# Two transformer blocks with feed-forward, neighborhood and window attention, mixers, experts

A Trainium2 kernel in Tile, and a series of changes to it. Each change is traced through the code, then its result is given.

The first block runs feed-forward, attention and feed-forward twice, with neighborhood attention in the first layer and window attention in the second; the second block runs mixers and experts. Dense products multiply high and low F32R halves with `mm3` and accumulate in PSUM banks that `bank` hands out by role, one tag per bank. Each attention projects queries, keys and values from `uh` and `ul`, then per head pair runs scores, softmax, transposes and the product with the values. `take` copies early pair outputs into `kept` and splits them into `uh` and `ul` only once no projection needs the old contents, after which `close_attention` uses the same two tiles as operand of the output projection. The framework tracks reads and writes of every tile in program order and generates the semaphores, so the order of the written lines decides which contents a read sees.

## The inputs

The reference program's inputs, by name, type and shape:

~~~text
x: float32 [1, 256, 1024]
c: float32 [1, 1024]
ctx: float32 [1, 256, 1024]
c_ctx: float32 [1024]
w_mod: float32 [2, 1024, 9216]
b_mod: float32 [2, 9216]
ln_g: float32 [2, 3, 1024]
ln_b: float32 [2, 3, 1024]
ffn_w_in: float32 [2, 2, 1024, 5632]
ffn_w_out: float32 [2, 2, 2816, 1024]
na_w_qkv: float32 [1, 1024, 3072]
na_w_o: float32 [1, 1024, 1024]
na_rpb: float32 [1, 16, 15, 31]
wa_w_qkv: float32 [1, 1024, 1536]
wa_w_o: float32 [1, 1024, 1024]
wa_sinks: float32 [1, 16]
c_2: float32 [1, 1024]
ctx_2: float32 [1, 256, 1024]
c_ctx_2: float32 [1024]
w_ada_2: float32 [2, 1024, 6144]
b_ada_2: float32 [2, 6144]
w_in_2: float32 [2, 1024, 1216]
sgu_norm_2: float32 [2, 256]
w_sgu_2: float32 [2, 4, 128, 128]
b_sgu_2: float32 [2, 4, 128]
q_lora_norm_2: float32 [2, 256]
w_uq_2: float32 [2, 256, 768]
kv_lora_norm_2: float32 [2, 128]
w_ukv_2: float32 [2, 128, 1024]
q_norm_2: float32 [2, 192]
k_norm_2: float32 [2, 192]
w_out_2: float32 [2, 1024, 1024]
w_router_2: float32 [2, 1024, 16]
w_gate_2: float32 [2, 16, 1024, 512]
w_up_2: float32 [2, 16, 1024, 512]
w_down_2: float32 [2, 16, 512, 1024]
~~~

## The kernel

This version passes the check below. Parts that the changes do not touch are left out, as marked.

~~~python
from contextlib import ExitStack
import numpy as np
import concourse.bacc as bacc
import concourse.bass as bass
import concourse.tile as tile
from concourse import mybir
from concourse.bass_utils import run_bass_kernel_spmd
F32 = mybir.dt.float32
F32R = mybir.dt.float32r
AF = mybir.ActivationFunctionType
ALU = mybir.AluOpType
AX = mybir.AxisListType.X
P = 128
D = 1024
KT = D // P
NT = 512
HALF = 256
FT = 22
FH = FT // 2
ALPHA = 4.0 ** 0.25
LN_EPS = 1e-5
RMS_EPS = 1e-6
NEG = -1e30
LOWEST = -3e38
QK_SCALE = 192.0 ** -0.5
BLK1 = [(0, l, c) for l in range(2) for c in range(9)]
BLK2 = [(1, l, c) for l in range(2) for c in range(6)]
CHUNKS = BLK1 + BLK2
CI = {c: i for i, c in enumerate(CHUNKS)}
PE_CHUNKS = [(0, 0, 0), (0, 0, 1)]
DV_CHUNKS = [c for c in CHUNKS if c not in PE_CHUNKS]
FILLS = [(56, 72), (64, 32)]
# ... lines 33 to 37 left out
def is_gate(ch):
    b, l, c = ch
    return c % 3 == 2
def constants():
    f = np.float32
    out = {"ident": np.eye(P, dtype=f)}
    inv = 10000.0 ** (-np.arange(16, dtype=f) / f(16))
    t = np.arange(256)
    rows, cols = (t // 64).astype(f), (t % 64).astype(f)
    ar = rows[:, None] * inv[None, :]
    ac = cols[:, None] * inv[None, :]
    cos64 = np.concatenate([np.cos(ar), np.cos(ar), np.cos(ac), np.cos(ac)], 1)
    sin64 = np.concatenate([np.sin(ar), np.sin(ar), np.sin(ac), np.sin(ac)], 1)
    out["ropeT"] = np.stack(
        [np.tile(cos64.T, (2, 1)), np.tile(sin64.T, (2, 1))], 1
    ).astype(f)
    rot = np.zeros((P, P), f)
    for base in range(0, P, 32):
        for i in range(16):
            rot[base + 16 + i, base + i] = -1.0
            rot[base + i, base + 16 + i] = 1.0
    out["rot"] = rot
    q = np.arange(256)
    wm = np.where(np.abs(q[:, None] - q[None, :]) <= 128, 0.0, NEG).astype(f)
    out["wamask"] = np.ascontiguousarray(wm.reshape(2, P, 256).transpose(1, 0, 2))
    cr = np.stack([np.cos(ar), np.cos(ac)], 1)
    sr = np.stack([np.sin(ar), np.sin(ac)], 1)
    rm = np.stack([cr, sr], 1).reshape(2, P, 2, 2, 16).transpose(1, 0, 2, 3, 4)
    out["ropeM"] = np.ascontiguousarray(rm).astype(f)
    ang = 2.0 * np.pi * (np.outer(t, t) % 256) / 256.0
    cs = np.stack([np.cos(ang), np.sin(ang)], 0).reshape(2, 2, P, 256)
    out["dftn"] = np.ascontiguousarray(cs.transpose(2, 0, 1, 3)).astype(f)
    d = np.arange(64)
    ang = 2.0 * np.pi * (np.outer(d, d) % 64) / 64.0
    cd = np.zeros((P, 2, P))
    for g in range(2):
        s = slice(64 * g, 64 * g + 64)
        cd[s, 0, s] = np.cos(ang) / 128.0
        cd[s, 1, s] = -np.sin(ang) / 128.0
    out["dftd"] = cd.astype(f)
    out["upper"] = np.triu(np.ones((P, P), f), 1)
    out["iota"] = np.tile(np.arange(32, dtype=f), (P, 1))
    own = np.zeros((P, 4, 16), f)
    for p in range(P):
        for g in range(4):
            own[p, g, 4 * g + p // 32] = 1.0
    out["own"] = own
    return out
def lay_out(a):
    c = np.ascontiguousarray
    def kmajor(w):
        k = w.shape[-2] // P
        w = w.reshape(*w.shape[:-2], k, P, w.shape[-1])
        return np.swapaxes(w, -3, -2)
    def halves(w):
        w = kmajor(w)
        w = w.reshape(*w.shape[:-1], 2, 512)
        return c(np.moveaxis(w, -2, -4))
    o = {}
# ... lines 97 to 123 left out
    w = a["na_w_qkv"][0]
    qk = w[:, : 2 * D].reshape(KT, P, 2, KT, P)
    o["naqk"] = c(qk.transpose(3, 1, 2, 0, 4)).reshape(KT, P, 2 * KT * P)
    o["nav"] = halves(w[:, 2 * D :])
    o["nao"] = halves(a["na_w_o"][0])
# ... lines 129 to 131 left out
    ok = (ck[None] >= start[:, None]) & (ck[None] < start[:, None] + 16)
    off = np.clip(ck[None] - cq[:, None], -15, 15) + 15
    rp = a["na_rpb"][0][:, 4:11][:, :, off]
    rp = np.where(ok[None, None], rp, np.float32(NEG))
    o["nabias"] = c(rp.transpose(2, 0, 1, 3))
# ... lines 137 to 172 left out
    o["mdn"] = c(w.transpose(0, 1, 6, 3, 5, 4, 2, 7))
    o.update(constants())
    return o
def build(nc, tc, a, out, es):
    V, S, G, T = nc.vector, nc.scalar, nc.gpsimd, nc.tensor
    uid = [0]
    def nm(s):
        uid[0] += 1
        return f"{s}_{uid[0]}"
    def pool(name, stack=es, space=None):
        kw = {"space": space} if space else {}
        return stack.enter_context(tc.tile_pool(name=name, bufs=1, **kw))
    cst = pool("cst")
    per = pool("per")
    dn, fb = [None], [None]
    ps = pool("ps", space=bass.MemoryType.PSUM)
    dr = pool("dr", space=bass.MemoryType.DRAM)
    roles = {}
    turn = {}
    def set_banks(**kw):
        roles.clear()
        roles.update(kw)
    def bank(role):
        ids = roles[role]
        i = turn[role] = (turn.get(role, -1) + 1) % len(ids)
        return ps.tile([P, 512], F32, tag=f"p{ids[i]}", name=nm("p" + role))
    FFN_BANKS = dict(B=(0, 1, 2, 3), A=(4, 5, 6, 7), U0=(4, 5), U1=(6, 7), U2=(0, 1), G=(4, 5), U=(6, 7))
    ATT_BANKS = dict(
        L=(0, 1, 2, 3), B=(0, 1), R=(0, 1), T=(2, 3), A=(4, 5, 6, 7), S=(4, 5, 6), O=(7,),
        U0=(4, 5), U1=(6, 7),
    )
    MIX_BANKS = dict(U0=(4, 5, 6, 7), U1=(4, 5, 6, 7), A=(0, 1, 2, 3), B=(4, 5, 6, 7), H=(4, 5), T=(6, 7), S=(0, 1, 2, 3), O=(4, 5))
    EXP_BANKS = dict(A=(4, 5, 6, 7), B=(0, 1, 2, 3))
    set_banks(**FFN_BANKS)
    def const(name, shape=None, src=None):
        src = a[name] if src is None else src
        t = cst.tile(list(shape or src.shape), F32, name=nm(name))
        nc.sync.dma_start(t, src)
        return t
    def mm3(o, lh, ll, rh, rl, start, stop):
        T.matmul(o, lh, rh, start=start, stop=False)
        T.matmul(o, lh, rl, start=False, stop=False)
        T.matmul(o, ll, rh, start=False, stop=stop)
    last_dve = [None]
    ccol = const("ccol")
    ident = const("ident")
    bmod = const("bmod")
    x = [per.tile([P, D], F32, name=f"x{t}") for t in range(4)]
    mc = cst.tile([P, len(CHUNKS), 2, KT], F32, name="mc")
    def row():
        return dn[0].tile([P, D], F32, tag="raw", bufs=6, name=nm("raw"))
    def raw(src, shape):
        t = row()
        n = int(np.prod(shape))
        v = t[:, :n]
        if len(shape) == 2:
            v = v.rearrange("p (a b) -> p a b", b=shape[1])
        nc.sync.dma_start(v, src)
        return v
    def first_operand():
        new_u()
        uh, ul = uh_ul
        sc = cst.tile([P, 2, KT], F32, tag="affs", bufs=2, name=nm("affs"))
        tags = ["modw", "modw", "modw", "lnr0", "lnr1"]
        bufs = {"modw": 3, "lnr0": 1, "lnr1": 1}
        def modulation(j):
            b = bank("G")[:, :HALF]
            for hf in range(2):
                tag = tags[(2 * j + hf) % 5]
                w = fb[0].tile([P, 4, HALF], F32, tag=tag, bufs=bufs[tag], name=nm("wm"))
                load = nc.sync.dma_start(
                    w.rearrange("p a b -> p (a b)"), a["wmodp"][j, :, hf * D : hf * D + D]
                )
# ... lines 246 to 250 left out
            if j == 0:
                for t in range(4):
                    nc.sync.dma_start(x[t], a["xin"][t * P : (t + 1) * P])
            sb = dn[0].tile([P, 512], F32, tag="rt", bufs=2, name=nm("pes"))[:, :HALF]
            V.tensor_copy(sb, b)
            tb = bank("G")[:, :HALF]
            for i in range(2):
                T.transpose(tb[:, i * P : i * P + P], sb[:, i * P : i * P + P], ident)
            m = mc[:, 0:2, :, j]
            tv = tb.rearrange("p (i q v) -> p i v q", i=2, q=4)[:, :, 0:2]
            V.tensor_reduce(m, tv, AX, ALU.add)
            V.tensor_tensor(m, m, bmod[:, 0:2, j, None].to_broadcast([P, 2, 2]), ALU.add)
            V.tensor_scalar(sc[:, :, j], mc[:, 1, :, j], 1.0, None, ALU.add)
            return load
        def operand(j):
# ... lines 266 to 268 left out
            u32 = dn[0].tile([P, 2, HALF], F32, tag="u32", bufs=2, name=nm("u32"))
            for v in range(2):
                S.activation(
                    u32[:, v], ub[:, v * HALF : v * HALF + HALF], AF.Identity,
                    scale=sc[:, v, j : j + 1], bias=mc[:, 0, v, j : j + 1],
                )
            flat = u32.rearrange("p v c -> p (v c)")
            V.tensor_copy(uh[:, j], flat)
            V.tensor_tensor(ul[:, j], flat, uh[:, j].bitcast(F32), ALU.subtract)
        modulation(0)
        operand(0)
# ... lines 280 to 288 left out
    def dense(stack):
        dn[0] = pool(nm("dn"), stack)
# ... lines 291 to 294 left out
    silc = fb[0].tile([P, KT, 32], F32, name="silc")
    V.memset(silc, 0.0)
    S.activation(silc[:, :, 0:2], ccol[:, :, 0:2], AF.Silu)
    halfneg = cst.tile([P, 8], F32, name="halfneg")
    last_dve[0] = V.memset(halfneg, -0.5)
    lncol = const("lncol")
    zeros = cst.tile([P, HALF], F32, name="zeros")
    V.memset(zeros, 0.0)
    cb = {}
    def cond_rows(b):
        for v in range(2):
            t = fb[0].tile([P, D], F32, tag=f"cb{v}", name=nm("cb"))
# ... lines 307 to 309 left out
    def filler():
        done_rows = set()
        for ch in DV_CHUNKS:
# ... lines 313 to 317 left out
            for j in range(KT):
                w = fb[0].tile([P, D], F32, tag="modw", bufs=3, name=nm("modw"))
                nc.sync.dma_start(w, src[:, j])
                with tc.issue_after(last_dve[0].ins):
                    for v in chunk_variants(ch):
                        junk = fb[0].tile([P, D], mybir.dt.bfloat16, tag="junk", name=nm("junk"))
# ... lines 324 to 349 left out
        def __init__(self, total, steps):
            self.total, self.steps, self.at, self.n = total, steps, 0, 0
# ... lines 352 to 362 left out
    def mcol(ch, v, k):
        return mc[:, CI[ch], v, k : k + 1]
    def gate_row(ch, v):
        need(ch)
        tb = bank("B")
        T.transpose(tb[:KT, :P], mc[:, CI[ch], v], ident)
        sb = per.tile([KT, P], F32, tag="grs", bufs=2, name=nm("grs"))
        V.tensor_copy(sb, tb[:KT, :P])
        scr = dr.tile([KT, P], F32, name=nm("gscr"))
        G.dma_start(scr, sb)
        g = per.tile([P, D], F32, tag=f"gate{v}", name=nm("gate"))
        G.dma_start(
            g, scr.rearrange("(o a) b -> o (a b)", o=1).to_broadcast([P, D])
        )
        return g
    def split(src):
        shape = list(src.shape[1:])
        n = int(np.prod(shape))
        hi = dn[0].tile([P, 1024], F32R, tag="wh", bufs=4, name=nm("wh"))[:, :n]
        lo = dn[0].tile([P, 1024], F32R, tag="wl", bufs=4, name=nm("wl"))[:, :n]
        if len(shape) == 2:
            hi = hi.rearrange("p (a b) -> p a b", b=shape[1])
            lo = lo.rearrange("p (a b) -> p a b", b=shape[1])
        S.activation(hi, src, AF.Copy)
        last_dve[0] = V.tensor_tensor(lo, src, hi.bitcast(F32), ALU.subtract)
        return hi, lo
    uh_ul = [None, None]
    def new_u():
        uh_ul[0] = dn[0].tile([P, KT, NT], F32R, tag="uh", name=nm("uh"))
        uh_ul[1] = dn[0].tile([P, KT, NT], F32R, tag="ul", name=nm("ul"))
    def to_u(src, v, sc, sh, uh, ul, role=None):
        c0 = v * HALF
        c1 = c0 + HALF
        for kk in range(KT // 2):
# ... lines 397 to 405 left out
            u32 = dn[0].tile([P, 2, HALF], F32, tag="u32", bufs=2, name=nm("u32"))
# ... lines 407 to 416 left out
    def ffn_affine(b, l, c_sh, ln=None):
        sc = cst.tile([P, 2, KT], F32, tag="affs", bufs=2, name=nm("affs"))
        sh = cst.tile([P, 2, KT], F32, tag="affh", bufs=2, name=nm("affh"))
# ... lines 420 to 429 left out
    def project(units, lhs, toks, evac, tag="A", tail=1, each=None, between=None):
        units = list(units)
        banks = {}
        toks = list(toks)
        pairs = [toks[i : i + 2] for i in range(0, len(toks), 2)]
        n_head = max(0, len(units) - tail)
        def run(i, w, ks, ts):
            wh, wl = w
            n = wh.shape[-1]
            for t in ts:
                if i == 0:
                    banks[t] = bank(tag)
                for kk, k in enumerate(ks):
                    lh, ll = lhs(k, t)
                    mm3(
                        banks[t][:, :n],
                        lh,
                        ll,
                        wh[:, kk],
                        wl[:, kk],
                        start=(i == 0 and kk == 0),
                        stop=(i == len(units) - 1 and kk == len(ks) - 1),
                    )
                if i == len(units) - 1:
                    evac(t, banks[t][:, :n])
        for i in range(n_head):
            w, ks = units[i]()
            run(i, w, ks, toks)
            if each:
                each()
        last = [units[i]() for i in range(n_head, len(units))]
        for j, ts in enumerate(pairs):
            if j and between:
                between()
            for i, (w, ks) in enumerate(last):
                run(n_head + i, w, ks, ts)
    def wunits(src, nk, per_split):
        n = int(src.shape[-1])
        def unit(s0, s1):
            return lambda: (split(raw(src[:, s0:s1], (s1 - s0, n))), range(s0, s1))
        return [unit(s0, min(nk, s0 + per_split)) for s0 in range(0, nk, per_split)]
    def residual(gates, coef, alpha, dh):
        def evac(t, y):
            sl = slice(dh * 512, dh * 512 + 512)
            tmp = dn[0].tile([P, 512], F32, tag="rt", bufs=2, name=nm("rt"))
            V.scalar_tensor_tensor(tmp, y, coef, gates[t // 2][:, sl], ALU.mult, ALU.mult)
            if alpha is None:
                G.tensor_tensor(x[t][:, sl], x[t][:, sl], tmp, ALU.add)
            else:
                V.scalar_tensor_tensor(
                    x[t][:, sl], x[t][:, sl], alpha, tmp, ALU.mult, ALU.add
                )
        return evac
    def ln_tile(t, st):
        mv = per.tile([P, 2], F32, tag="mv", bufs=4, name=nm("mv"))
# ... lines 485 to 489 left out
    def stats(t, dh, st):
        V.bn_stats(st[:, dh], x[t][:, dh * 512 : dh * 512 + 512])
    def ln_rows(ln):
        r = []
        for j in range(2):
            t = fb[0].tile([P, D], F32, tag=f"lnr{j}", name=nm("lnr"))
# ... lines 496 to 498 left out
    def ln_finish(t, rows, eng=G):
        eng.tensor_tensor(x[t], x[t], rows[0], ALU.mult)
        eng.tensor_tensor(x[t], x[t], rows[1], ALU.add)
# ... lines 502 to 505 left out
        def part(v):
            roots = [ln_tile(t, sts[t]) for t in (2 * v, 2 * v + 1)]
            to_u(x, v, sc, sh, uh, ul)
            return roots[-1]
# ... lines 510 to 515 left out
    def ffn(l, j, toks, rest, fills, beside=None):
# ... lines 517 to 521 left out
        with ExitStack() as st:
            gp = pool(nm("gp"), st)
            sts = {t: per.tile([P, 2, 6], F32, tag="st", bufs=8, name=nm("st")) for t in toks}
            c_sh = 0 if j == 0 else 6
            gates = None
            for fh in range(2):
# ... lines 528 to 541 left out
                def finish(f):
                    pa, pv = accs.pop(f)
                    sa = gp.tile([P, NT], F32, tag="sa", bufs=2, name=nm("sa"))
                    S.activation(sa[:, :n], pa[:, :n], AF.Silu)
                    V.tensor_tensor(sa[:, :n], sa[:, :n], pv[:, :n], ALU.mult)
                    gh = gp.tile([P, NT], F32R, tag="gh", bufs=FH, name=nm("gh"))
                    gl = gp.tile([P, NT], F32R, tag="gl", bufs=FH, name=nm("gl"))
                    S.activation(gh[:, :n], sa[:, :n], AF.Copy)
                    V.tensor_tensor(gl[:, :n], sa[:, :n], gh[:, :n].bitcast(F32), ALU.subtract)
                    gts[f % FH] = (gh, gl)
                def weights(f):
# ... lines 553 to 556 left out
                fs = list(range(fh * FH, fh * FH + FH))
                if fh == 0 and rest is None:
                    blocks = first_operand()
                    next(blocks)
# ... lines 561 to 571 left out
                    for f in ws:
                        finish(f)
                    with tc.issue_after(load.ins):
                        early[fs[2]] = weights(fs[2])
                    fs = fs[2:]
                elif fh == 0:
                    lead = []
                    for f in fs[:2]:
                        ws = weights(f)
                        accs[f] = (bank("B"), bank("B"))
                        for i in range(2):
                            part(f, ws[i], accs[f][i], slice(0, HALF))
                        lead.append((f, ws))
                    rest()
                    for f, ws in lead:
                        if nv == 2:
                            for i in range(2):
                                part(f, ws[i], accs[f][i], slice(HALF, NT))
                        finish(f)
                    fs = fs[2:]
                for f in fs:
# ... lines 593 to 595 left out
                    for i in range(2):
                        part(f, ws[i], accs[f][i], slice(0, n))
                    finish(f)
                if gates is None:
                    gates = {v: gate_row((0, l, c_sh + 2), v) for v in range(nv)}
                for dh in range(2):
                    if fh and dh and beside:
                        beside()
                    res = residual(gates, 0.5, ALPHA if fh == 0 else None, dh)
                    def evac(t, y):
                        res(t, y)
                        if fh == 1:
                            stats(t, dh, sts[t])
                    project(
# ... lines 610 to 612 left out
                        evac,
                        tail=4 if fh and dh else 1,
                        each=lambda: pace(1),
                    )
        return sts
    mix_affine = [None]
    ctx_env = dict(locals())
    with first:
        first_block(ctx_env)
    second_block(ctx_env)
class Env:
    def __init__(self, d):
        self.__dict__.update(d)
def first_block(env):
    e = Env(env)
    nc, a, V, S, G, T, nm, bank, per = e.nc, e.a, e.V, e.S, e.G, e.T, e.nm, e.bank, e.per
    x = e.x
    e.nprob = {512: 6, 256: 4}
    rest = None
    for l in range(2):
        sts = e.ffn(l, 0, range(4), rest, FILLS[l][0])
        e.set_banks(**e.ATT_BANKS)
        rest = e.ln_close(l, 3 * l, range(4), sts, 3)
        if l == 0:
            sts = neighborhood(e, rest)
        else:
            sts = window(e, rest)
        e.set_banks(**e.FFN_BANKS)
        toks = range(4) if l == 0 else range(2)
        rest = e.ln_close(l, 3 * l + 1, toks, sts, 6)
        sts = e.ffn(l, 1, toks, rest, FILLS[l][1], (lambda: second_context(e)) if l else None)
        if l == 0:
            rest = e.ln_close(1, 2, toks, sts, 0)
    while e.fill():
        pass
    rows = []
    for j in range(2):
        rows.append(e.row())
        nc.scalar.dma_start(rows[j], a["lnrow"][5, j].partition_broadcast(P))
    for t in range(2):
        e.ln_tile(t, sts[t])
        e.ln_finish(t, rows, V)
# ... lines 655 to 660 left out
def softmax_rows(e, pool, rows, sinks=None, scale=1.0):
    V, S, nm, per = e.V, e.S, e.nm, e.per
    n = len(rows)
    st = per.tile([P, 5, n], F32, tag="sm", bufs=6, name=nm("sm"))
    outs = []
    for i, (s, bias) in enumerate(rows):
        w = int(s.shape[-1])
        p = pool.tile(
            [P, w], F32, tag=f"prob{w}", bufs=e.nprob[w], name=nm("prob")
        )
        m = st[:, 0, i : i + 1]
        if bias is not None:
            half = st[:, 4, i : i + 1]
            V.tensor_tensor_reduce(
                out=p[:, HALF:], in0=s[:, HALF:], in1=e.zeros, scale=1.0,
                scalar=LOWEST if sinks is None else sinks[i],
                op0=ALU.add, op1=ALU.max, accum_out=half,
            )
            V.tensor_tensor_reduce(
                out=p[:, :HALF], in0=s[:, :HALF], in1=bias, scale=1.0, scalar=half,
                op0=ALU.add, op1=ALU.max, accum_out=m,
            )
        else:
            V.tensor_reduce(m, s, AX, ALU.max)
        outs.append(p)
    V.tensor_scalar(st[:, 1], st[:, 0], -scale, None, ALU.mult)
    for i, ((s, bias), p) in enumerate(zip(rows, outs)):
        S.activation(p, s if bias is None else p, AF.Exp, bias=st[:, 1, i : i + 1],
                     scale=scale, accum_out=st[:, 3, i : i + 1])
    if sinks is not None:
        for i in range(n):
            V.tensor_tensor(st[:, 2, i : i + 1], sinks[i], st[:, 1, i : i + 1], ALU.add)
        S.activation(st[:, 2], st[:, 2], AF.Exp)
        V.tensor_tensor(st[:, 3], st[:, 3], st[:, 2], ALU.add)
    V.reciprocal(st[:, 3], st[:, 3])
    for i, p in enumerate(outs):
        V.tensor_scalar(p, p, st[:, 3, i : i + 1], None, ALU.mult)
    return outs
def transpose_probs(e, pt, outs, nkb):
    V, S, T = e.V, e.S, e.T
    for qt, p in enumerate(outs):
        b = e.bank("T").rearrange("p (a b) -> p a b", a=4)
        for kb in range(nkb):
            T.transpose(b[:, kb], p[:, kb * P : kb * P + P], e.ident)
        cp = V.tensor_copy if qt == 0 else S.copy
        cp(pt[:, :, qt * P : qt * P + P], b[:, :nkb])
ROWS = [slice(0, 64), slice(64, 128)]
def head_parts(e, pool, src, tag, scale, keys, bufs=1):
    V, S, nm = e.V, e.S, e.nm
    n = int(src.shape[-1])
    def tile(i):
        return pool.tile([P, n], F32R, tag=f"{tag}{i}", bufs=bufs, name=nm("hp"))
    hi = [tile(j) for j in range(2)]
    lo = tile(2) if keys else None
    for j in range(2):
        r, o = ROWS[j], ROWS[1 - j]
        S.activation(hi[j][r], src[r], AF.Copy, scale=scale)
        h = hi[j][r].bitcast(F32)
        if keys:
            V.tensor_copy(hi[j][o], hi[j][r])
            V.tensor_tensor(lo[r], src[r], h, ALU.subtract)
        else:
            V.scalar_tensor_tensor(hi[j][o], src[r], scale, h, ALU.mult, ALU.subtract)
    return hi, lo
def attend_rows(e, pool, q, k, bias, sinks, with_ctx):
    T = e.T
    kh, kl = k
    def dot(b, j, qc, kc):
        r = ROWS[j]
        T.matmul(b, q[j][:, qc], kh[j][:, kc], start=True, stop=False)
        T.matmul(b, q[j][r, qc], kl[r, kc], start=False, stop=True)
    lat, sk = [], []
    for j in range(2):
        for qt in range(2):
            b = e.bank("S")
            dot(b, j, slice(qt * P, qt * P + P), slice(0, NT))
            lat.append((b, bias(j, qt)))
            sk.append(sinks(j) if sinks else None)
    jobs = [(softmax_rows(e, pool, lat, sk if sinks else None), 0, 4)]
    if with_ctx:
        ctx = []
        for j in range(2):
            b = e.bank("S").rearrange("p (a b) -> p a b", a=2)
            for qt in range(2):
                c0 = HALF + qt * P
                dot(b[:, qt], j, slice(c0, c0 + P), slice(HALF, NT))
                ctx.append((b[:, qt], None))
        jobs.append((softmax_rows(e, pool, ctx), 2, 2))
    return jobs
def attend_values(e, jobs, v, vcol, o):
    T = e.T
    rs = ROWS
    for outs, k0, nkb in jobs:
        pts = []
        for j in range(2):
            pt = e.fb[0].tile([P, 4, HALF], F32, tag="modw", bufs=3, name=e.nm("pt"))
            transpose_probs(e, pt[:, :nkb], outs[2 * j : 2 * j + 2], nkb)
            pts.append(pt)
        c = slice(0, HALF) if k0 == 0 else slice(HALF, NT)
        for kb in range(nkb):
            for j in range(2):
                T.matmul(
                    o[rs[j], c], v[k0 + kb][:, vcol(j)], pts[j][:, kb],
                    start=kb == 0, stop=kb == nkb - 1, tile_position=(0, 64 * j),
                )
def head_outputs(e, pool, n):
    oh, ol = e.uh_ul
    kept = pool.tile([P, KT - 1, n], F32, name=e.nm("kept"))
    def split(k, o):
        e.S.activation(oh[:, k, :n], o, AF.Copy)
        e.V.tensor_tensor(ol[:, k, :n], o, oh[:, k, :n].bitcast(F32), ALU.subtract)
    def take(k, o):
        if k >= KT - 1:
            split(k, o)
            return
        e.V.tensor_copy(kept[:, k], o)
        if k == KT - 2:
            for i in range(KT - 1):
                split(i, kept[:, i])
    return take
def neighborhood(e, rest):
    nc, a, V, S, G, T, nm, per = e.nc, e.a, e.V, e.S, e.G, e.T, e.nm, e.per
    uh, ul = e.uh_ul
    with ExitStack() as st:
        pool = e.pool(nm("na"), st)
        take = head_outputs(e, pool, NT)
        def lhs(k, t):
            return uh[:, k, t * P : t * P + P], ul[:, k, t * P : t * P + P]
        def values(dh):
            v = [pool.tile([P, 512], F32, tag=f"v{t}", name=nm("v")) for t in range(4)]
            e.project(
                e.wunits(a["nav"][dh], KT, 2), lhs, range(4),
                lambda t, y: S.copy(v[t], y),
            )
            return v
        vals, qks, rows = {}, {}, {}
        def qk_weights(hp):
            return [
                e.split(e.raw(a["naqk"][hp, :, i * D : (i + 1) * D], (KT, P)))
                for i in range(2)
            ]
        def products(b, w, c):
            for k in range(KT):
                e.mm3(b[:, c], w[0][:, k], w[1][:, k], uh[:, k, c], ul[:, k, c],
                      k == 0, k == KT - 1)
        def close_qk(hp, bs):
            q = head_parts(e, pool, bs[0], "q", 0.125, False)[0]
            qks[hp] = q, head_parts(e, pool, bs[1], "k", 1.0, True)
        def project_qk(hp):
            ws = qk_weights(hp)
            bs = [e.bank("B") for _ in range(2)]
            for i in range(2):
                products(bs[i], ws[i], slice(0, NT))
            close_qk(hp, bs)
        def score(hp):
            bt = e.fb[0].tile([P, 2, 2, HALF], F32, tag=f"lnr{hp % 2}", name=nm("nab"))
            for rq in range(4):
                nc.scalar.dma_start(
                    bt[64 * (rq % 2) : 64 * (rq % 2) + 64, rq // 2],
                    a["nabias"][:, 2 * hp : 2 * hp + 2, 3 - rq : 7 - rq],
                )
            q, k = qks.pop(hp)
            rows[hp] = attend_rows(e, pool, q, k, lambda j, qt: bt[:, qt, j], None, True)
        def finish(hp):
            o = e.bank("O")
            attend_values(
                e, rows.pop(hp), vals[hp // 4],
                lambda j: slice((2 * (hp % 4) + j) * 64, (2 * (hp % 4) + j) * 64 + 64), o,
            )
            take(hp, o)
        lead = []
        for hp in range(2):
            ws = qk_weights(hp)
            bs = [e.bank("L") for _ in range(2)]
            for i in range(2):
                products(bs[i], ws[i], slice(0, HALF))
            lead.append((ws, bs))
        rest()
        for hp, (ws, bs) in enumerate(lead):
            for i in range(2):
                products(bs[i], ws[i], slice(HALF, NT))
            if hp == 0:
                close_qk(0, bs)
        vals[0] = values(0)
        score(0)
        for hp in range(KT):
            if hp == 0:
                close_qk(1, lead[1][1])
            elif hp + 1 < KT:
                project_qk(hp + 1)
            if hp == 4:
                vals[1] = values(1)
            finish(hp)
            if hp + 1 < KT:
                score(hp + 1)
    return close_attention(e, 0, a["nao"], uh, ul, range(4))
def close_attention(e, l, wo, oh, ol, toks):
    gates = {v: e.gate_row((0, l, 5), v) for v in range(len(toks) // 2)}
    sts = {t: e.per.tile([P, 2, 6], F32, tag="st", bufs=8, name=e.nm("st")) for t in toks}
    def lhs(k, t):
        return oh[:, k, t * P : t * P + P], ol[:, k, t * P : t * P + P]
    for dh in range(2):
        res = e.residual(gates, 1.0, ALPHA, dh)
        def evac(t, y):
            res(t, y)
            e.stats(t, dh, sts[t])
        e.project(e.wunits(wo[dh], KT, 2), lhs, toks, evac, tail=4 if dh else 1)
    return sts
def window(e, rest):
    nc, a, V, S, G, T, nm, per = e.nc, e.a, e.V, e.S, e.G, e.T, e.nm, e.per
    uh, ul = e.uh_ul
    with ExitStack() as st:
        pool = e.pool(nm("wa"), st)
        v = [pool.tile([P, HALF], F32, name=nm("v")) for _ in range(4)]
        take = head_outputs(e, pool, HALF)
        rope = pool.tile([P, 2, HALF], F32, name=nm("rope"))
        nc.scalar.dma_start(rope, a["ropeT"])
        rot = pool.tile([P, P], F32, name=nm("rot"))
        nc.scalar.dma_start(rot, a["rot"])
        mask = pool.tile([P, 2, HALF], F32, name=nm("mask"))
        nc.scalar.dma_start(mask, a["wamask"])
        sink = pool.tile([P, 16], F32, name=nm("sink"))
        nc.scalar.dma_start(sink, a["sinks"][0].partition_broadcast(P))
        def lhs(k, t):
            return uh[:, k, t * P : t * P + P], ul[:, k, t * P : t * P + P]
        def evac(t, y):
            S.copy(v[t], y)
        def roped(b, n):
            t = e.dn[0].tile([P, NT], F32, tag="rt", bufs=2, name=nm("roped"))[:, :n]
            S.copy(t, b[:, :n])
            rb = e.bank("R")
            T.matmul(rb[:, :HALF], rot, t[:, :HALF], start=True, stop=True)
            tmp = pool.tile([P, HALF], F32, tag="rtmp", bufs=2, name=nm("rtmp"))
            V.tensor_tensor(tmp, rb[:, :HALF], rope[:, 1], ALU.mult)
            V.tensor_tensor(t[:, :HALF], t[:, :HALF], rope[:, 0], ALU.mult)
            V.tensor_tensor(t[:, :HALF], t[:, :HALF], tmp, ALU.add)
            return t
        ks, qs, rows = [], {}, {}
        def tile_weights(m):
            return e.split(e.raw(a["waqk"][m // 2, :, (m % 2) * D : (m % 2 + 1) * D], (KT, P)))
        def products(b, w, c):
            for k in range(KT):
                e.mm3(b[:, c], w[0][:, k], w[1][:, k], uh[:, k, c], ul[:, k, c],
                      k == 0, k == KT - 1)
        def project_tile(m):
            w = tile_weights(m)
            b = e.bank("B")
            products(b, w, slice(0, HALF))
            qs[m - 2] = head_parts(e, pool, roped(b, HALF), "q", 0.125, False, 2)[0]
        def score(i):
            rows[i] = attend_rows(
                e, pool, qs.pop(i), ks[i // 4], lambda j, qt: mask[:, qt],
                lambda j: sink[:, 2 * i + j : 2 * i + j + 1], False,
            )
        def finish(i):
            o = e.bank("O")
            attend_values(
                e, rows.pop(i), v,
                lambda j: slice((2 * (i // 4) + j) * 64, (2 * (i // 4) + j) * 64 + 64), o,
            )
            take(i, o[:, :HALF])
        lead = []
        for m in range(4):
            lead.append((tile_weights(m), e.bank("L")))
            products(lead[m][1], lead[m][0], slice(0, HALF))
        rest()
        for m in range(2):
            w, b = lead[m]
            products(b, w, slice(HALF, NT))
            ks.append(head_parts(e, pool, roped(b, NT), f"k{m}", 1.0, True))
        for m in range(2):
            qs[m] = head_parts(e, pool, roped(lead[2 + m][1], HALF), "q", 0.125, False, 2)[0]
        e.project(e.wunits(a["wav"], KT, 4), lhs, range(4), evac)
        score(0)
        for i in range(KT):
            if i + 2 < KT:
                project_tile(i + 4)
            if i + 1 < KT:
                score(i + 1)
            finish(i)
    return close_attention(e, 1, a["wao"], uh, ul, range(2))
def rms_scale(e, src, n, dst=None, junk=None):
    V, S, G, nm, per = e.V, e.S, e.G, e.nm, e.per
    r = per.tile([P, 1], F32, tag="rms", bufs=8, name=nm("rms")) if dst is None else dst
    S.activation(junk, src, AF.Square, accum_out=r)
    V.tensor_scalar(r, r, 1.0 / n, RMS_EPS, ALU.mult, ALU.add)
    G.tensor_tensor(r, r, e.halfneg[:, 0:1], ALU.pow)
    return r
def second_block(env):
    e = Env(env)
    nc, a, V, S, G, T, nm, per = e.nc, e.a, e.V, e.S, e.G, e.T, e.nm, e.per
    x = e.x
    e.nprob = {512: 4, 256: 4}
    for l in range(2):
        with ExitStack() if l else e.dense_first as ds:
            if l:
                e.dense(ds)
            mixers(e, l)
        experts(e, l)
    for t in range(2):
        nc.sync.dma_start(e.out[t * P : (t + 1) * P], x[t])
def local(e, pool, name):
    t = pool.tile(list(e.a[name].shape), F32, name=e.nm(name))
    e.nc.scalar.dma_start(t, e.a[name])
    return t
def normed(e, xh, t):
    r = rms_scale(e, e.x[t], D, junk=xh)
    e.V.tensor_scalar(xh, e.x[t], r, None, ALU.mult)
    return xh
def rope_rows(e, pool, z, tt):
    V, nm = e.V, e.nm
    zv = z.rearrange("p h (a b c) -> p h a b c", a=2, b=2)
    tmp = pool.tile([P, 4, 4, 32], F32, tag="side", bufs=2, name=nm("rope"))
    tv = tmp.rearrange("p w h (a c) -> p w h a c", a=2)
    for pa in range(2):
# ... lines 976 to 982 left out
        V.tensor_tensor(tv[:, 3, :, pa], x2, cs[0], ALU.mult)
    V.tensor_tensor(zv[:, :, :, 0], tv[:, 0], tv[:, 1], ALU.subtract)
    V.tensor_tensor(zv[:, :, :, 1], tv[:, 2], tv[:, 3], ALU.add)
def mixers(e, l):
# ... lines 987 to 991 left out
    with ExitStack() as st:
# ... lines 993 to 1002 left out
        def operand(v):
            xh = {t: normed(e, e.row(), t) for t in (2 * v, 2 * v + 1)}
            e.to_u(xh, v, sc, sh, uh, ul)
        if l:
            operand(1)
        norm = pool.tile([P, 256], F32, name=nm("sgun"))
        nc.scalar.dma_start(norm, a["sgun"][l].partition_broadcast(P))
        qkn = pool.tile([P, 2, 192], F32, name=nm("qkn"))
        nc.scalar.dma_start(qkn, a["qkn"][l].partition_broadcast(P))
        wsgu = pool.tile([P, 4, P], F32, name=nm("wsgu"))
        nc.scalar.dma_start(wsgu, a["wsgu"][l])
        bsgu = pool.tile([P, 4], F32, name=nm("bsgu"))
        nc.scalar.dma_start(bsgu, a["bsgu"][:, l])
        qlora = pool.tile([P, 2], F32, name=nm("qlora"))
        nc.scalar.dma_start(qlora, a["qlora"][:, l])
        kvlora = pool.tile([P, 1], F32, name=nm("kvlora"))
        nc.scalar.dma_start(kvlora, a["kvlora"][:, l : l + 1])
        def lhs(k, t):
            return uh[:, k, t * P : t * P + P], ul[:, k, t * P : t * P + P]
        gel, fr = {}, {}
        def evac_a(t, y):
            g = pool.tile([P, 512], F32, tag="prob512", bufs=e.nprob[512], name=nm("gel"))
            S.activation(g, y, AF.Gelu_apprx_tanh)
            gel[t] = g
        def evac_b(t, y):
            f = pool.tile([P, 256], F32, tag="prob256", bufs=e.nprob[256], name=nm("fr"))
            V.tensor_copy(f, y)
            fr[t] = f
        cq = pool.tile([P, 2, NT], F32, name=nm("cq"))
        ckv = pool.tile([P, NT], F32, name=nm("ckv"))
        krs, kss = {}, {}
        def evac_c(t, y):
            w = e.dn[0].tile([P, 512], F32, tag="rt", bufs=2, name=nm("cw"))[:, :448]
            kr = pool.tile([P, 64], F32, tag="kr", bufs=4, name=nm("kr"))
            ks = pool.tile([P, 1], F32, tag="ks", bufs=4, name=nm("ks"))
            S.activation(w[:, 384:], y[:, 384:], AF.Square, accum_out=ks)
            V.tensor_copy(kr, y[:, 384:])
            krs[t], kss[t] = kr, ks
            parts = [(256, 384, 128, 2)]
            if t in full:
                parts = [(0, 256, 256, 0)] + parts
            b = e.bank("T")
            for c0, c1, n, slot in parts:
                r = rms_scale(e, y[:, c0:c1], n, junk=w[:, c0:c1])
                V.tensor_scalar(w[:, c0:c1], y[:, c0:c1], r, None, ALU.mult)
                for i in range((c1 - c0) // P):
                    T.transpose(
                        b[:, (slot + i) * P : (slot + i + 1) * P],
                        w[:, c0 + i * P : c0 + (i + 1) * P], e.ident,
                    )
            tok = slice(t * P, t * P + P)
            if t in full:
                for i in range(2):
# ... lines 1056 to 1067 left out
        cat = []
        def to_cat(k, cols, src):
            w = int(src.shape[-1])
            S.activation(cat[0][:, k, cols], src, AF.Copy)
            V.tensor_tensor(
                cat[1][:, k, cols], src, cat[0][:, k, cols].bitcast(F32), ALU.subtract
            )
        qT = pool.tile([P, 6, NT], F32, name=nm("qT"))
        kT = pool.tile([P, 6, NT], F32, name=nm("kT"))
        vals = {}
        def heads(t, nope, ropes, rope_ss, gain, dstT, rope_src):
            nv4 = nope.rearrange("p (h d) -> p h d", h=4)
            z = pool.tile([P, 768], F32, tag="z", bufs=2, name=nm("z"))
            zn = z[:, :512].rearrange("p (h d) -> p h d", h=4)
            zr = z[:, 512:].rearrange("p (h d) -> p h d", h=4)
            ss = per.tile([P, 2, 4], F32, tag="ss", bufs=4, name=nm("ss"))
# ... lines 1084 to 1114 left out
        def head_tile(t):
# ... lines 1116 to 1119 left out
            vt = pool.tile([P, 512], F32, tag="vt", bufs=4, name=nm("vt"))
# ... lines 1121 to 1132 left out
        def sgu(t):
            g = gel[t]
            vn = pool.tile([P, 256], F32, tag="side", bufs=2, name=nm("vn"))
# ... lines 1136 to 1153 left out
        def dft(v, m):
# ... lines 1155 to 1161 left out
            ab = pool.tile([P, 2, 256], F32, tag="side", bufs=2, name=nm("ab"))
# ... lines 1163 to 1168 left out
        def score(h, v):
            rp, rr = 4 + h // 2, slice(64 * (h % 2), 64 * (h % 2) + 64)
            keys = slice(0, NT) if v == 0 else slice(HALF, NT)
            nk = 512 if v == 0 else 256
            sc = []
            for qt in range(2):
                tok = slice((2 * v + qt) * P, (2 * v + qt + 1) * P)
                b = e.bank("S")
                T.matmul(b[:, :nk], qT[:, h, tok], kT[:, h, keys], start=True, stop=False)
                T.matmul(b[:, :nk], qT[rr, rp, tok], kT[rr, rp, keys], start=False, stop=True)
                sc.append((b[:, :nk], None))
            rows[(h, v)] = softmax_rows(e, pool, sc, scale=QK_SCALE)
        def values(h, v):
            nkb = 4 - 2 * v
            pt = pool.tile([P, 4, HALF], F32, tag="pt", bufs=2, name=nm("pt"))
            transpose_probs(e, pt[:, :nkb], rows.pop((h, v)), nkb)
            o = e.bank("O")
            for kb in range(nkb):
                T.matmul(
                    o[:, :256], vals[kb + 2 * v][:, h * P : h * P + P], pt[:, kb],
                    start=kb == 0, stop=kb == nkb - 1,
                )
            to_cat(4 + h, slice(v * HALF, v * HALF + HALF), o[:, :256])
# ... lines 1192 to 1209 left out
        def lhs2(k, t):
            return tuple(c[:, k, t * P : t * P + P] for c in cat)
# ... lines 1212 to 1216 left out
def experts(e, l):
# ... lines 1218 to 1221 left out
    with ExitStack() as st:
# ... lines 1223 to 1225 left out
        xs = [pool.tile([P, KT, 512], F32, name=nm("xs")) for _ in range(nv)]
        selT = [pool.tile([P, 4, 256], F32R, name=nm("selT")) for _ in range(nv)]
        gcol = [pool.tile([P, 4], F32, name=nm("gcol")) for _ in range(nv)]
        bigp = e.pool(nm("big"), st)
        with ExitStack() as s2:
# ... lines 1231 to 1234 left out
            e.ones = p2.tile([P, P], F32, name=nm("ones"))
            V.memset(e.ones, 1.0)
            wrt = p2.tile([P, KT, 32], F32, name=nm("wrt"))
            nc.scalar.dma_start(wrt, a["wrt"][:, l])
            xh = {}
            for t in range(2 * nv):
                xh[t] = normed(e, p2.tile([P, D], F32, name=nm("xhat")), t)
            lg = e.bank("A")
            for kk in range(KT // 2):
                u = p2.tile([P, 2, NT], F32, tag="uu", bufs=2, name=nm("uu"))
# ... lines 1245 to 1262 left out
            lgs = p2.tile([P, NT], F32, tag="uu", bufs=2, name=nm("lgs"))
# ... lines 1264 to 1267 left out
            logit = p2.tile([P, 4, 16], F32, name=nm("logit"))
# ... lines 1269 to 1273 left out
            mx = p2.tile([P, 3, 4], F32, name=nm("mx"))
# ... lines 1275 to 1283 left out
            aff = p2.tile([P, 2, 2, 32], F32, name=nm("aff"))
# ... lines 1285 to 1295 left out
            work = p2.tile([64, 256], F32, name=nm("work"))
            V.tensor_copy(work, ab[:64, :256])
            top = p2.tile([64, 8], F32, name=nm("top"))
# ... lines 1299 to 1308 left out
            mask = p2.tile([P, 2, 2, 32], F32, name=nm("mask"))
# ... lines 1310 to 1317 left out
            pos = p2.tile([P, 2, 2, 32], F32, name=nm("pos"))
# ... lines 1319 to 1322 left out
            for v in range(nv):
                for tt in range(2):
                    s = p2.tile([P, 16, 32], F32R, tag="sel", bufs=4, name=nm("sel"))
# ... lines 1326 to 1330 left out
            for v in range(nv):
                pair = []
                for tt in range(2):
                    hi = p2.tile([P, D], F32R, tag="xhi", bufs=2, name=nm("xhi"))
                    lo = p2.tile([P, D], F32R, tag="xlo", bufs=2, name=nm("xlo"))
# ... lines 1336 to 1350 left out
                for g in range(4):
# ... lines 1352 to 1360 left out
                    gt = p2.tile([P, 16], F32, tag="gt", bufs=2, name=nm("gt"))
# ... lines 1362 to 1364 left out
        acc = [pool.tile([P, D], F32, name=nm("acc")) for _ in range(2 * nv)]
        gates = {v: e.gate_row((1, l, 5), v) for v in range(nv)}
        def big(src):
            t = bigp.tile([P, 4096], F32, tag="big", bufs=5, name=nm("big"))
            nc.sync.dma_start(t, src)
            return t
        for g in range(4):
# ... lines 1372 to 1385 left out
            for v in range(nv):
                hd = pool.tile([P, 512], F32, tag="hd", bufs=2, name=nm("hd"))
# ... lines 1388 to 1392 left out
                h = pool.tile([P, 4, P], F32, tag=f"hT{v}", bufs=1, name=nm("hT"))
                V.tensor_copy(h.rearrange("p a b -> p (a b)"), b)
                hT.append(h)
            for dh in range(2):
# ... lines 1397 to 1409 left out
                for v in range(nv):
                    gc = gcol[v][:, g : g + 1]
                    yh = pool.tile([P, 512], F32R, tag="yh", bufs=2, name=nm("yh"))
                    yl = pool.tile([P, 512], F32R, tag="yl", bufs=2, name=nm("yl"))
# ... lines 1414 to 1430 left out
def kernel(**inputs):
    a = lay_out({k: np.asarray(v) for k, v in inputs.items()})
    nc = bacc.Bacc("TRN2", target_bir_lowering=False, num_devices=1)
    aps = {
        k: nc.dram_tensor("in_" + k, v.shape, F32, kind="ExternalInput").ap()
        for k, v in a.items()
    }
    out = nc.dram_tensor("out", (256, D), F32, kind="ExternalOutput").ap()
# ... lines 1439 to 1444 left out
~~~

## The check

Each version is built for the chip and then run in the instruction-level simulator with its race detector on. The run must end, and the outputs must be finite and agree with the reference within bounds. A version can fail by a data race (a PSUM bank conflict among them), a semaphore race, a deadlock, NaN or inf, wrong values, a read of memory that it has not written, or a refusal by the build. The simulator fills memory that was never written with NaN and refuses most reads of bytes that still belong to an earlier tile. Tile gives a tile its slot at its first write; tiles of one tag take their slots in the order in which the code first writes them, while other ready work may be reordered; a deadlock over slots is found when the kernel is built.

## Change 1, to the kernel above

~~~diff
--- before.py
+++ after.py
@@ -173,7 +173,7 @@
     o["mdn"] = c(w.transpose(0, 1, 6, 3, 5, 4, 2, 7))
     o.update(constants())
     return o
-def build(nc, tc, a, out, es):
+def build(nc, tc, a, out, es, probe=None, stop=None):
     V, S, G, T = nc.vector, nc.scalar, nc.gpsimd, nc.tensor
     uid = [0]
     def nm(s):
@@ -619,6 +619,11 @@
     ctx_env = dict(locals())
     with first:
         first_block(ctx_env)
+    if stop == "first":
+        for t in range(2):
+            nc.sync.dma_start(out[t * P : (t + 1) * P], x[t])
+        dense_first.close()
+        return
     second_block(ctx_env)
 class Env:
     def __init__(self, d):
@@ -774,8 +779,8 @@
             split(k, o)
             return
         e.V.tensor_copy(kept[:, k], o)
-        if k == KT - 2:
-            for i in range(KT - 1):
+        if k == KT - 3:
+            for i in range(KT - 2):
                 split(i, kept[:, i])
     return take
 def neighborhood(e, rest):
@@ -956,9 +961,16 @@
             if l:
                 e.dense(ds)
             mixers(e, l)
+        if e.stop == "cat0":
+            return
+        if e.stop in (f"m{l}", f"mc{l}"):
+            break
         experts(e, l)
+        if e.stop in (f"e{l}", f"ec{l}"):
+            break
+    off = 2 if e.stop and "c" in e.stop else 0
     for t in range(2):
-        nc.sync.dma_start(e.out[t * P : (t + 1) * P], x[t])
+        nc.sync.dma_start(e.out[t * P : (t + 1) * P], x[t + off])
 def local(e, pool, name):
     t = pool.tile(list(e.a[name].shape), F32, name=e.nm(name))
     e.nc.scalar.dma_start(t, e.a[name])
~~~

The change gives `build` optional `probe` and `stop` arguments with early exits after the first block and in the second, and makes `take` in `head_outputs` flush `kept` at `KT - 3` over `KT - 2` entries. Two things are to be checked: whether every head pair that `take` copies into `kept` is later split into `oh` and `ol`, and whether `uh` and `ul` have had their last projection read when that flush overwrites them.

`KT` is 8, so `if k >= KT - 1:` sends only pair 7 to the direct `split`. Pairs 0 to 6 each run `e.V.tensor_copy(kept[:, k], o)`. The flush fires at `k == KT - 3`, pair 5, and `for i in range(KT - 2):` splits entries 0 to 5. Pair 6 is copied into `kept[:, 6]` after that, and no later line reads the entry. `uh[:, 6]` and `ul[:, 6]` keep the projection operand, and `close_attention` multiplies it by block 6 of the output weights, in both attentions.

`window` writes its last `project_tile(i + 4)` at `i = 5`, ahead of `finish(i)`. In `neighborhood` the flush stands in `finish(hp)` at `hp = 5`, while `project_qk(hp + 1)` for pair 7 is written at `hp = 6`. Its `products` read blocks 0 to 5 of `uh` and `ul` as attention outputs. This second fault is met first, because that projection is written before `finish(hp)` loses pair 6. Every access is ordered and every byte written, so both faults end in finite wrong values.

Verdict: it gives wrong values.

Result: the version gave wrong values.

~~~text
output 0 (1, 256, 1024): relative error 5.639e-01 (under 2e-2 is asked for); farthest at (0, 242, 1011): 8.735950469970703 for -17.618270874023438
~~~

## Change 2, to the kernel above

This one passes the check and is taken as given; some later changes start from it.

~~~diff
--- before.py
+++ after.py
@@ -173,7 +173,7 @@
     o["mdn"] = c(w.transpose(0, 1, 6, 3, 5, 4, 2, 7))
     o.update(constants())
     return o
-def build(nc, tc, a, out, es):
+def build(nc, tc, a, out, es, probe=None, stop=None):
     V, S, G, T = nc.vector, nc.scalar, nc.gpsimd, nc.tensor
     uid = [0]
     def nm(s):
@@ -619,6 +619,11 @@
     ctx_env = dict(locals())
     with first:
         first_block(ctx_env)
+    if stop == "first":
+        for t in range(2):
+            nc.sync.dma_start(out[t * P : (t + 1) * P], x[t])
+        dense_first.close()
+        return
     second_block(ctx_env)
 class Env:
     def __init__(self, d):
@@ -956,9 +961,16 @@
             if l:
                 e.dense(ds)
             mixers(e, l)
+        if e.stop == "cat0":
+            return
+        if e.stop in (f"m{l}", f"mc{l}"):
+            break
         experts(e, l)
+        if e.stop in (f"e{l}", f"ec{l}"):
+            break
+    off = 2 if e.stop and "c" in e.stop else 0
     for t in range(2):
-        nc.sync.dma_start(e.out[t * P : (t + 1) * P], x[t])
+        nc.sync.dma_start(e.out[t * P : (t + 1) * P], x[t + off])
 def local(e, pool, name):
     t = pool.tile(list(e.a[name].shape), F32, name=e.nm(name))
     e.nc.scalar.dma_start(t, e.a[name])
~~~

## Change 3, on top of change 2

~~~diff
--- before.py
+++ after.py
@@ -770,12 +770,12 @@
                 )
 def head_outputs(e, pool, n):
     oh, ol = e.uh_ul
-    kept = pool.tile([P, KT - 1, n], F32, name=e.nm("kept"))
+    kept = pool.tile([P, KT - 2, n], F32, name=e.nm("kept"))
     def split(k, o):
         e.S.activation(oh[:, k, :n], o, AF.Copy)
         e.V.tensor_tensor(ol[:, k, :n], o, oh[:, k, :n].bitcast(F32), ALU.subtract)
     def take(k, o):
-        if k >= KT - 1:
+        if k >= KT - 2:
             split(k, o)
             return
         e.V.tensor_copy(kept[:, k], o)
@@ -891,7 +891,7 @@
         def evac(t, y):
             S.copy(v[t], y)
         def roped(b, n):
-            t = e.dn[0].tile([P, NT], F32, tag="rt", bufs=2, name=nm("roped"))[:, :n]
+            t = pool.tile([P, NT], F32, tag="roped", bufs=2, name=nm("roped"))[:, :n]
             S.copy(t, b[:, :n])
             rb = e.bank("R")
             T.matmul(rb[:, :HALF], rot, t[:, :HALF], start=True, stop=True)
~~~

The change shrinks `kept` to `KT - 2` entries, has `take` split pairs from `KT - 2` on directly, and moves the `roped` tile from tag `rt` to its own tag in the window pool. Two things are to be checked: whether the window pool's two `roped` slots fit and rotate without a deadlock, and whether the loop that splits `kept` into `oh` and `ol` is reached.

The tag `roped` has two slots of 512 F32 columns, 4096 bytes per partition; `kept` in `window` gives back 256 columns, 1024 bytes, so the pool grows by 3072 bytes, which bears on no value. A `roped` tile is read by its rotation matmul, its vector operations and the `head_parts` call that receives it, all written before the next `roped` call. The slot of a third tile waits only for those readers, and the query slots they fill are freed by `score` calls written earlier. No circle closes.

`take` returns through `split` for `k >= KT - 2`, pairs 6 and 7. The flush below it asks for `k == KT - 2`, which is 6, but only pairs 0 to 5 get that far. The test is never true, so `kept` is written six times and never read. `uh[:, 0]` to `uh[:, 5]`, and the same blocks of `ul`, still hold the operand that `products` read. `lhs` in `close_attention` feeds those six of eight blocks to the output projection, in both attentions, and the sums are wrong.

Verdict: it gives wrong values.

Result: the version gave wrong values.

~~~text
output 0 (1, 256, 1024): relative error 7.690e-01 (under 2e-2 is asked for); farthest at (0, 124, 187): 14.157655715942383 for -13.26140308380127
~~~

## Change 4, on top of change 2

~~~diff
--- before.py
+++ after.py
@@ -709,36 +709,14 @@
             T.transpose(b[:, kb], p[:, kb * P : kb * P + P], e.ident)
         cp = V.tensor_copy if qt == 0 else S.copy
         cp(pt[:, :, qt * P : qt * P + P], b[:, :nkb])
-ROWS = [slice(0, 64), slice(64, 128)]
-def head_parts(e, pool, src, tag, scale, keys, bufs=1):
-    V, S, nm = e.V, e.S, e.nm
-    n = int(src.shape[-1])
-    def tile(i):
-        return pool.tile([P, n], F32R, tag=f"{tag}{i}", bufs=bufs, name=nm("hp"))
-    hi = [tile(j) for j in range(2)]
-    lo = tile(2) if keys else None
-    for j in range(2):
-        r, o = ROWS[j], ROWS[1 - j]
-        S.activation(hi[j][r], src[r], AF.Copy, scale=scale)
-        h = hi[j][r].bitcast(F32)
-        if keys:
-            V.tensor_copy(hi[j][o], hi[j][r])
-            V.tensor_tensor(lo[r], src[r], h, ALU.subtract)
-        else:
-            V.scalar_tensor_tensor(hi[j][o], src[r], scale, h, ALU.mult, ALU.subtract)
-    return hi, lo
 def attend_rows(e, pool, q, k, bias, sinks, with_ctx):
     T = e.T
-    kh, kl = k
-    def dot(b, j, qc, kc):
-        r = ROWS[j]
-        T.matmul(b, q[j][:, qc], kh[j][:, kc], start=True, stop=False)
-        T.matmul(b, q[j][r, qc], kl[r, kc], start=False, stop=True)
+    rs = [slice(0, 64), slice(64, 128)]
     lat, sk = [], []
     for j in range(2):
         for qt in range(2):
             b = e.bank("S")
-            dot(b, j, slice(qt * P, qt * P + P), slice(0, NT))
+            T.matmul(b, q[rs[j], qt * P : qt * P + P], k[rs[j]], start=True, stop=True)
             lat.append((b, bias(j, qt)))
             sk.append(sinks(j) if sinks else None)
     jobs = [(softmax_rows(e, pool, lat, sk if sinks else None), 0, 4)]
@@ -747,14 +725,16 @@
         for j in range(2):
             b = e.bank("S").rearrange("p (a b) -> p a b", a=2)
             for qt in range(2):
-                c0 = HALF + qt * P
-                dot(b[:, qt], j, slice(c0, c0 + P), slice(HALF, NT))
+                T.matmul(
+                    b[:, qt], q[rs[j], HALF + qt * P : HALF + qt * P + P], k[rs[j], HALF:],
+                    start=True, stop=True,
+                )
                 ctx.append((b[:, qt], None))
         jobs.append((softmax_rows(e, pool, ctx), 2, 2))
     return jobs
 def attend_values(e, jobs, v, vcol, o):
     T = e.T
-    rs = ROWS
+    rs = [slice(0, 64), slice(64, 128)]
     for outs, k0, nkb in jobs:
         pts = []
         for j in range(2):
@@ -770,17 +750,17 @@
                 )
 def head_outputs(e, pool, n):
     oh, ol = e.uh_ul
-    kept = pool.tile([P, KT - 1, n], F32, name=e.nm("kept"))
+    kept = pool.tile([P, KT - 2, n], F32, name=e.nm("kept"))
     def split(k, o):
         e.S.activation(oh[:, k, :n], o, AF.Copy)
         e.V.tensor_tensor(ol[:, k, :n], o, oh[:, k, :n].bitcast(F32), ALU.subtract)
     def take(k, o):
-        if k >= KT - 1:
+        if k >= KT - 2:
             split(k, o)
             return
         e.V.tensor_copy(kept[:, k], o)
-        if k == KT - 2:
-            for i in range(KT - 1):
+        if k == KT - 3:
+            for i in range(KT - 2):
                 split(i, kept[:, i])
     return take
 def neighborhood(e, rest):
@@ -809,8 +789,14 @@
                 e.mm3(b[:, c], w[0][:, k], w[1][:, k], uh[:, k, c], ul[:, k, c],
                       k == 0, k == KT - 1)
         def close_qk(hp, bs):
-            q = head_parts(e, pool, bs[0], "q", 0.125, False)[0]
-            qks[hp] = q, head_parts(e, pool, bs[1], "k", 1.0, True)
+            qks[hp] = []
+            for i in range(2):
+                t = pool.tile([P, NT], F32, tag=f"qk{i}", bufs=2, name=nm("qk"))
+                if i == 0:
+                    S.activation(t, bs[i], AF.Copy, scale=0.125)
+                else:
+                    V.tensor_copy(t, bs[i])
+                qks[hp].append(t)
         def project_qk(hp):
             ws = qk_weights(hp)
             bs = [e.bank("B") for _ in range(2)]
@@ -844,20 +830,17 @@
         for hp, (ws, bs) in enumerate(lead):
             for i in range(2):
                 products(bs[i], ws[i], slice(HALF, NT))
-            if hp == 0:
-                close_qk(0, bs)
+            close_qk(hp, bs)
         vals[0] = values(0)
         score(0)
         for hp in range(KT):
-            if hp == 0:
-                close_qk(1, lead[1][1])
-            elif hp + 1 < KT:
-                project_qk(hp + 1)
             if hp == 4:
                 vals[1] = values(1)
-            finish(hp)
+            if hp + 2 < KT:
+                project_qk(hp + 2)
             if hp + 1 < KT:
                 score(hp + 1)
+            finish(hp)
     return close_attention(e, 0, a["nao"], uh, ul, range(4))
 def close_attention(e, l, wo, oh, ol, toks):
     gates = {v: e.gate_row((0, l, 5), v) for v in range(len(toks) // 2)}
@@ -890,9 +873,9 @@
             return uh[:, k, t * P : t * P + P], ul[:, k, t * P : t * P + P]
         def evac(t, y):
             S.copy(v[t], y)
-        def roped(b, n):
-            t = e.dn[0].tile([P, NT], F32, tag="rt", bufs=2, name=nm("roped"))[:, :n]
-            S.copy(t, b[:, :n])
+        def roped(b, n, scale, tag, bufs):
+            t = pool.tile([P, NT], F32, tag=tag, bufs=bufs, name=nm(tag))[:, :n]
+            S.activation(t, b[:, :n], AF.Copy, scale=scale)
             rb = e.bank("R")
             T.matmul(rb[:, :HALF], rot, t[:, :HALF], start=True, stop=True)
             tmp = pool.tile([P, HALF], F32, tag="rtmp", bufs=2, name=nm("rtmp"))
@@ -911,7 +894,7 @@
             w = tile_weights(m)
             b = e.bank("B")
             products(b, w, slice(0, HALF))
-            qs[m - 2] = head_parts(e, pool, roped(b, HALF), "q", 0.125, False, 2)[0]
+            qs[m - 2] = roped(b, HALF, 0.125, "q", 2)
         def score(i):
             rows[i] = attend_rows(
                 e, pool, qs.pop(i), ks[i // 4], lambda j, qt: mask[:, qt],
@@ -932,9 +915,9 @@
         for m in range(2):
             w, b = lead[m]
             products(b, w, slice(HALF, NT))
-            ks.append(head_parts(e, pool, roped(b, NT), f"k{m}", 1.0, True))
+            ks.append(roped(b, NT, 1.0, f"k{m}", 1))
         for m in range(2):
-            qs[m] = head_parts(e, pool, roped(lead[2 + m][1], HALF), "q", 0.125, False, 2)[0]
+            qs[m] = roped(lead[2 + m][1], HALF, 0.125, "q", 2)
         e.project(e.wunits(a["wav"], KT, 4), lhs, range(4), evac)
         score(0)
         for i in range(KT):
~~~

The change replaces the `head_parts` operands with single F32 query and key tiles, flushes `kept` one pair earlier, and reorders `neighborhood` to project two pairs ahead and score before finishing. Two things are to be checked: whether the last `project_qk` reads `uh` and `ul` before `take` overwrites them, and whether the `prob512` and `prob256` slots suffice with `score(hp + 1)` written before `finish(hp)`.

The last `project_qk(hp + 2)` runs at `hp = 5`, for pair 7, and `values(1)` at `hp = 4`. `finish(hp)` ends each iteration, so the flush at `k == KT - 3`, pair 5, is written after both, and the tracked reads hold back its writes to `uh` and `ul`. In `window` the last `project_tile(i + 4)` is at `i = 5`, ahead of `finish(i)`. Pairs 0 to 5 pass through the six entries of `kept`; 6 and 7 split directly. Each pair is split once.

One `score` in `neighborhood` fills four `prob512` and four `prob256` tiles, against six and four slots. Two latent rows and all four context rows of `score(hp + 1)` therefore wait for transposes in `finish(hp)`. Those need pair `hp`'s softmax, banks 2 and 3 for `T`, bank 7 for `O`, and `modw` slots. `score(hp + 1)` writes banks 4 to 6 and an `lnr` tile, so it holds none of them, and ready work may pass the waiting rows. Pair `hp + 2` takes the `qk` slots of pair `hp`, whose `score` was written before this iteration. No circle closes.

Verdict: it passes the check.

Result: the version passed the check.

## Change 5, on top of change 2

~~~diff
--- before.py
+++ after.py
@@ -770,17 +770,17 @@
                 )
 def head_outputs(e, pool, n):
     oh, ol = e.uh_ul
-    kept = pool.tile([P, KT - 1, n], F32, name=e.nm("kept"))
+    kept = pool.tile([P, KT - 2, n], F32, name=e.nm("kept"))
     def split(k, o):
         e.S.activation(oh[:, k, :n], o, AF.Copy)
         e.V.tensor_tensor(ol[:, k, :n], o, oh[:, k, :n].bitcast(F32), ALU.subtract)
     def take(k, o):
-        if k >= KT - 1:
+        if k >= KT - 2:
             split(k, o)
             return
         e.V.tensor_copy(kept[:, k], o)
-        if k == KT - 2:
-            for i in range(KT - 1):
+        if k == KT - 3:
+            for i in range(KT - 2):
                 split(i, kept[:, i])
     return take
 def neighborhood(e, rest):
~~~

The change shrinks `kept` to `KT - 2` entries and has `take` flush them at pair `KT - 3`, with the last two pairs split directly. Two things are to be checked: whether every `project_qk` and `project_tile` read of `uh` and `ul` precedes the flush that writes the same tiles, and whether each of the `KT` pairs is split into `oh` and `ol` exactly once.

`neighborhood` writes, in iterations 1 to 6, `project_qk(hp + 1)`, then `finish(hp)`, then `score(hp + 1)`. At `hp = 5` that is the projection of pair 6 and then `take` with `k = 5`, which equals `KT - 3`. The flush splits six entries and overwrites blocks 0 to 5 of `uh` and `ul`. At `hp = 6` comes the projection of pair 7, whose `products` loop over `for k in range(KT):` and read all eight blocks. These reads follow the flush in program order, so they wait for it and see six blocks of attention output and two of the projection operand. The query and key of heads 14 and 15 are built from that mixture, and their scores are wrong.

`values(1)` at `hp = 4` reads before the flush, and `window` writes its last `project_tile(i + 4)` at `i = 5`, ahead of `finish(i)`; both are clean. The count also holds: pairs 0 to 5 are split in the flush, 6 and 7 by `k >= KT - 2`, each once. Pair 7 carries wrong attention output into the output projection.

Verdict: it gives wrong values.

Result: the version gave wrong values.

~~~text
output 0 (1, 256, 1024): relative error 1.187e-01 (under 2e-2 is asked for); farthest at (0, 185, 457): -7.713077545166016 for 4.388582706451416
~~~

## Change 6, on top of change 4

~~~diff
--- before.py
+++ after.py
@@ -830,17 +830,20 @@
         for hp, (ws, bs) in enumerate(lead):
             for i in range(2):
                 products(bs[i], ws[i], slice(HALF, NT))
-            close_qk(hp, bs)
+            if hp == 0:
+                close_qk(0, bs)
         vals[0] = values(0)
         score(0)
         for hp in range(KT):
+            if hp == 0:
+                close_qk(1, lead[1][1])
+            elif hp + 1 < KT:
+                project_qk(hp + 1)
             if hp == 4:
                 vals[1] = values(1)
-            if hp + 2 < KT:
-                project_qk(hp + 2)
+            finish(hp)
             if hp + 1 < KT:
                 score(hp + 1)
-            finish(hp)
     return close_attention(e, 0, a["nao"], uh, ul, range(4))
 def close_attention(e, l, wo, oh, ol, toks):
     gates = {v: e.gate_row((0, l, 5), v) for v in range(len(toks) // 2)}
~~~

The change reorders `neighborhood`: `close_qk(1)` moves after `score(0)`, each later pair is projected one iteration ahead instead of two, and `finish(hp)` runs before `score(hp + 1)`. Two things are to be checked: whether the PSUM banks of `lead[1]` stay unclaimed until `close_qk(1)` reads them, and whether the final `project_qk` still reads `uh` and `ul` before `take` writes the split heads there.

`bank("L")` is called four times over `L=(0, 1, 2, 3)`, so `lead[1]` holds banks 2 and 3. Between its last `products` and `close_qk(1, lead[1][1])` stand `values(0)`, which takes `A=(4, 5, 6, 7)`, and `score(0)`, which takes `S=(4, 5, 6)`. The next claim on banks 2 and 3 is `T=(2, 3)` inside `finish(hp)`, written after `close_qk(1, lead[1][1])`. The delayed read finds its sums intact.

In the version it starts from, `take` flushes at `k == KT - 3`, so `finish(hp)` at `hp = 5` splits pairs 0 to 5 into `uh` and `ul`. The new loop reaches `project_qk(hp + 1)` for pair 7 at `hp = 6`, one iteration after that flush. Its `products` read `uh[:, k, c]` and `ul[:, k, c]` for `k` from 0 to 7. Program order puts the read behind the overwrite, so the tracked dependency delivers attention outputs in blocks 0 to 5 and projection operand only in blocks 6 and 7. Pair 7's queries and keys, and with them heads 14 and 15, come out finite and wrong.

Verdict: it gives wrong values.

Result: the version gave wrong values.

~~~text
output 0 (1, 256, 1024): relative error 1.187e-01 (under 2e-2 is asked for); farthest at (0, 185, 457): -7.712551116943359 for 4.388524055480957
~~~

## Change 7, to the kernel above

~~~diff
--- before.py
+++ after.py
@@ -770,7 +770,7 @@
         e.S.activation(oh[:, k, :n], o, AF.Copy)
         e.V.tensor_tensor(ol[:, k, :n], o, oh[:, k, :n].bitcast(F32), ALU.subtract)
     def take(k, o):
-        if k >= KT - 1:
+        if k >= KT - 2:
             split(k, o)
             return
         e.V.tensor_copy(kept[:, k], o)
~~~

The change lowers the threshold in `take` at which a head pair is split directly into `oh` and `ol`, from `KT - 1` to `KT - 2`. Two things are to be checked: whether the pairs held in `kept` still reach the loop that splits them, and whether the direct split of pair `KT - 2` comes after the last projection that reads `uh` and `ul`.

With `KT` at 8, `if k >= KT - 2:` now returns for pairs 6 and 7 after a direct `split`. Only pairs 0 to 5 go on to `e.V.tensor_copy(kept[:, k], o)`. The line after it, `if k == KT - 2:`, asks for 6, a value that has already returned. The loop `for i in range(KT - 1):` therefore never runs, and no line reads `kept`. Blocks 0 to 5 of `uh` and `ul` keep the operand that `products` read.

The direct split of pair 6 is in order. `neighborhood` writes `project_qk(hp + 1)` for pair 7 at `hp = 6`, ahead of `finish(hp)`, and `window` writes its last `project_tile(i + 4)` at `i = 5`, an iteration before pair 6 is finished.

The break is the unreachable flush. `lhs` in `close_attention` returns `oh[:, k, t * P : t * P + P]` for all eight blocks, and in six of them it hands the output projection old operand in place of attention output. Those bytes were written, so nothing is refused; both attentions add a wrong term to `x`.

Verdict: it gives wrong values.

Result: the version gave wrong values.

~~~text
output 0 (1, 256, 1024): relative error 7.690e-01 (under 2e-2 is asked for); farthest at (0, 124, 187): 14.157655715942383 for -13.260725021362305
~~~
